# A change to a kernel

A Trainium2 kernel in Tile for eight cores. Each change is traced through the code before it is run; then its result is given, and at the end why.

## The inputs

From the reference program:

~~~python
D_MODEL = 1024
BATCH = 1
SEQ = 1024
DEPTH = 2
N_MIXERS = 2
N_A_LAYERS = (DEPTH + N_MIXERS - 1) // N_MIXERS
N_B_LAYERS = DEPTH // N_MIXERS
SSM_EXPAND = 2
D_INNER = SSM_EXPAND * D_MODEL
HEAD_DIM = 64
N_HEADS = D_INNER // HEAD_DIM
N_GROUPS = 4
HEADS_PER_GROUP = N_HEADS // N_GROUPS
D_STATE = 128
SSM_CONV = 4
CONV_DIM = D_INNER + 2 * N_GROUPS * D_STATE
D_IN_PROJ = 2 * D_INNER + 2 * N_GROUPS * D_STATE + N_HEADS
CHUNK = 128
DT_MIN = 0.001
DT_MAX = 0.1
CONV_KERNEL = 31
D_FF = -(-8 * D_MODEL // (3 * 256)) * 256
EPS = 1e-5
kernel_name = "hybrid_ssd_conformer_trunk"
_drawn_inputs = setup_float32
def setup_float32(seed: int = 0) -> dict:
    key = jax.random.key(0)
    ks = iter(jax.random.split(key, 40))
    def nrm(shape, scale):
        return jax.random.normal(next(ks), shape, jnp.float32) * scale
    na, nb = N_A_LAYERS, N_B_LAYERS
    x = nrm((BATCH, SEQ, D_MODEL), 1.0)
    u = jax.random.uniform(next(ks), (na, N_HEADS), jnp.float32)
    dt0 = jnp.exp(u * (math.log(DT_MAX) - math.log(DT_MIN)) + math.log(DT_MIN))
    dt0 = jnp.maximum(dt0, 1e-4)
    ssm_dt_bias = dt0 + jnp.log(-jnp.expm1(-dt0))
    ssm_a_log = jnp.log(jax.random.uniform(next(ks), (na, N_HEADS), jnp.float32, 1.0, 16.0))
    return {
        "x": x,
        "ssm_norm": 1.0 + nrm((na, D_MODEL), 0.05),
        "ssm_w_in": nrm((na, D_MODEL, D_IN_PROJ), D_MODEL ** -0.5),
        "ssm_conv_w": nrm((na, SSM_CONV, CONV_DIM), SSM_CONV ** -0.5),
        "ssm_conv_b": nrm((na, CONV_DIM), 0.02),
        "ssm_dt_bias": ssm_dt_bias,
        "ssm_a_log": ssm_a_log,
        "ssm_d": 1.0 + nrm((na, N_HEADS), 0.1),
        "ssm_gate_norm": 1.0 + nrm((na, D_INNER), 0.05),
        "ssm_w_out": nrm((na, D_INNER, D_MODEL), D_INNER ** -0.5),
        "cv_norm": 1.0 + nrm((nb, D_MODEL), 0.05),
        "cv_w_pw1": nrm((nb, D_MODEL, 2 * D_MODEL), D_MODEL ** -0.5),
        "cv_b_pw1": nrm((nb, 2 * D_MODEL), 0.02),
        "cv_dw_w": nrm((nb, CONV_KERNEL, D_MODEL), CONV_KERNEL ** -0.5),
        "cv_dw_b": nrm((nb, D_MODEL), 0.02),
        "cv_ln_g": 1.0 + nrm((nb, D_MODEL), 0.05),
        "cv_ln_b": nrm((nb, D_MODEL), 0.02),
        "cv_w_pw2": nrm((nb, D_MODEL, D_MODEL), D_MODEL ** -0.5),
        "cv_b_pw2": nrm((nb, D_MODEL), 0.02),
        "ffn_norm": 1.0 + nrm((DEPTH, D_MODEL), 0.05),
        "ffn_w_gate": nrm((DEPTH, D_MODEL, D_FF), D_MODEL ** -0.5),
        "ffn_w_up": nrm((DEPTH, D_MODEL, D_FF), D_MODEL ** -0.5),
        "ffn_w_down": nrm((DEPTH, D_FF, D_MODEL), D_FF ** -0.5),
        "final_norm": 1.0 + nrm((D_MODEL,), 0.05),
    }
def setup_float32(seed=0):
    import zlib
    import numpy as np
    out = dict(_drawn_inputs(seed))
    spreads = {}
    factors = {'cv_norm': 2.73, 'cv_b_pw1': 6.642, 'cv_dw_b': 11.923, 'cv_ln_b': 7.398, 'cv_b_pw2': 4.492}
    for name, (base, spread) in spreads.items():
        noise = np.random.default_rng([zlib.crc32(name.encode()), seed]).standard_normal(out[name].shape)
        drawn = base * np.exp(spread * noise) if base else spread * noise
        out[name] = __import__('jax').numpy.asarray(drawn.astype(out[name].dtype))
    for name, factor in factors.items():
        out[name] = (out[name] * factor).astype(out[name].dtype)
    return out
def setup_inputs():
    return {k: jnp.asarray(v).astype(jnp.bfloat16) for k, v in setup_float32(0).items()}
~~~

## The kernel

This version passes the check below. Parts that the changes do not touch are left out, as marked.

~~~python
from concourse import mybir
import concourse.bass as bass
BF = mybir.dt.bfloat16
F32 = mybir.dt.float32
AF = mybir.ActivationFunctionType
# ... lines 6 to 13 stand in the diff
    return {
        "cv_dw_w": (None, None, ALL8),
        "cv_dw_b": (None, ALL8),
        "ssm_gate_norm": (None, ALL8),
        "ssm_dt_bias": (None, ALL8),
        "ssm_a_log": (None, ALL8),
        "ssm_d": (None, ALL8),
    }
def kernel(tc, ins, outs):
    nc = tc.nc
    out = outs[0]
    V, S, T, G = nc.vector, nc.scalar, nc.tensor, nc.gpsimd
    pid = nc.sync.partition_id()
    grp = pid // 2
    from contextlib import ExitStack
    with ExitStack() as st:
        const = st.enter_context(tc.sbuf_pool(name="const", bufs=1))
        wring = st.enter_context(tc.sbuf_pool(name="wring", bufs=RING))
        main = st.enter_context(tc.sbuf_pool(name="main", bufs=1))
        ident = const.tile([128, 128], BF, name="ident")
        ones = const.tile([128, 128], BF, name="ones")
        umask = const.tile([128, 128], BF, name="umask")
# ... lines 36 to 43 stand in the diff
            G.tensor_scalar(dst, src, 1.0 / n, EPS, OP.mult, OP.add)
            G.tensor_tensor(dst, dst, mhalf[:, :dst.shape[1]], OP.pow)
        G.affine_select(out=ident[:], in_=ones[:], pattern=[[-1, 128]], compare_op=OP.is_equal, fill=0.0, base=0, channel_multiplier=1)
# ... lines 47 to 55 stand in the diff
        cc_cm = tc.collective(replica_groups=[list(range(8))], shared_outs=[a2a_f[:], cin[:, 32:], cT_f[:]], sems=3)
        cc = cc_cm.__enter__()
# ... lines 58 to 94 stand in the diff
        prow(40, 8, ins["cv_ln_b"][0, :].rearrange("(k p) -> k p", p=128))
        prow(48, 16, ins["cv_b_pw1"][0, :].rearrange("(k p) -> k p", p=128))
# ... lines 97 to 116 stand in the diff
        def ffn_specs(l):
            for c in range(6):
                n = 512 if c < 5 else 256
                for nm, src in (("g", "ffn_w_gate"), ("u", "ffn_w_up")):
                    specs.append(((nm, l, c), ins[src][l, :, c * 512:c * 512 + n].rearrange("(k p) c -> p k c", p=128), (8, n)))
                specs.append((("d", l, c), ins["ffn_w_down"][l, c * 512:c * 512 + n, :].rearrange("(k p) c -> p k c", p=128), (n // 128, 1024)))
        ffn_specs(0)
        for i in range(4):
            specs.append((("p1", i), None, (8, 512)))
        for i in range(2):
            specs.append((("p2", i), ins["cv_w_pw2"][0, i * 512:(i + 1) * 512, :].rearrange("(k p) c -> p k c", p=128), (4, 1024)))
        ffn_specs(1)
# ... lines 129 to 135 stand in the diff
            todo, held[:] = held[:], []
            for p in todo:
                pump(p)
        def pump(pool=None):
            pool = pool or wring
            if nxt[0] >= len(specs):
                return
            if nxt[0] >= gate["limit"]:
                held.append(pool)
                return
            dep = gate["behind"]
            key, ap, shp = specs[nxt[0]]
            nxt[0] += 1
            t = pool.tile([128, shp[0], shp[1]], BF, name="wt", tag="wt")
            pools[key] = pool
            if key[0] == "p1":
                i = key[1]
                for hh in range(2):
                    d = nc.sync.dma_start(out=t[:, :, hh * 256:(hh + 1) * 256],
                                      in_=ins["cv_w_pw1"][0, :, hh * 1024 + i * 256: hh * 1024 + (i + 1) * 256].rearrange("(k p) c -> p k c", p=128))
            else:
                d = nc.sync.dma_start(out=t[:], in_=ap)
            for g in dep:
                tc.add_manual_dep(d.ins, g, mybir.DependencyInfo(mybir.DependencyClass.Sync, mybir.DependencyReason.DATA), reason="weights behind the exchange")
# ... lines 160 to 347 stand in the diff
        a2a_y = a2a_f[:].bitcast(BF)
        pa_cm.close()
        pb = st.enter_context(tc.sbuf_pool(name="pb", bufs=1))
        tw = st.enter_context(tc.sbuf_pool(name="tw", bufs=2))
        pacc = st.enter_context(tc.psum_pool(name="pacc", bufs=1))
        pg = st.enter_context(tc.psum_pool(name="pg", bufs=2))
# ... lines 354 to 361 stand in the diff
        lo = pb.tile([128, 1024], BF, name="lo", tag="lo")
        for hf in range(2):
            hs = slice(hf * 512, (hf + 1) * 512)
            for g in range(4):
                p = pg.tile([128, 512], F32, name="pg_t", tag="g" if g % 2 else "u")
                for k in range(4):
                    kb = 4 * g + k
                    T.matmul(p[:], a2a_y[:, kb // 2, (kb % 2) * 128:(kb % 2) * 128 + 128], W[("wo", g)][:, k, hs], start=(k == 0), stop=(k == 3))
                if g == 3:
                    V.scalar_tensor_tensor(hb[:, hs], p[:], gs[:, g:g + 1], h1[:, hs], OP.mult, OP.add)
                V.scalar_tensor_tensor(h1[:, hs], p[:], gs[:, g:g + 1], xown[:, hs] if g == 0 else h1[:, hs], OP.mult, OP.add)
        for g in range(4):
            done(("wo", g))
        def halfT(hT, i, gcol):
            tp = pg.tile([128, 4, 128], BF, name="tp2", tag="tp", bufs=1)
            for k in range(4):
                T.transpose(tp[:, k, :], hb[:, i * 512 + k * 128:i * 512 + (k + 1) * 128], ident[:])
            V.tensor_tensor(hT[:, 4 * i:4 * i + 4, :], tp[:], bc(prb[:, gcol + 4 * i:gcol + 4 * i + 4], 128), OP.mult)
        def stats(src):
            junk = tw.tile([128, 1024], BF, name="junk2", bufs=1)
            ss = tw.tile([128, 2], F32, name="ss2")
            for i in range(2):
                S.activation(junk[:, i * 512:(i + 1) * 512], src(i), AF.Square, accum_out=ss[:, i:i + 1])
            rr = tw.tile([128, 1], F32, name="rr2")
            G.tensor_tensor(rr[:], ss[:, 0:1], ss[:, 1:2], OP.add)
            rsq(rr[:], rr[:], 1024)
            return rr
        def rbcast(rr):
            dr = tw.tile([128, 128], F32, name="dr2")
            V.tensor_scalar(dr[:], identf[:], rr[:], None, OP.mult)
            rp = pg.tile([128, 128], F32, name="rp2", tag="misc", bufs=1)
            T.matmul(rp[:], onesf[:], dr[:], start=True, stop=True)
            rb = tw.tile([128, 128], F32, name="rb")
            V.tensor_copy(out=rb[:], in_=rp[:])
            return rb
        accv = lambda i: acc[:, i, :]
        def ffn(l, src, seed, late=None):
            hT = tw.tile([128, 8, 128], BF, name="hT")
            for i in range(2):
                halfT(hT, i, 8 + 8 * l)
            rb = rbcast(stats(src))
            pend = []
            def down(items, last):
                for hf in range(2):
                    for (c, hid, nb) in items:
                        for j in range(nb):
                            T.matmul(accv(hf), hid[:, j, :], W[("d", l, c)][:, j, hf * 512:(hf + 1) * 512],
                                     start=False, stop=(c == 5 and j == nb - 1), skip_group_check=True)
                for it in items:
                    done(("d", l, it[0]))
            for c in range(6):
                nb = 4 if c < 5 else 2
                pgt = pg.tile([128, 4, 128], F32, name="pgt", tag="g")
                put = pg.tile([128, 4, 128], F32, name="put", tag="u")
                for nm, p in (("g", pgt), ("u", put)):
                    for j in range(nb):
                        for k in range(8):
                            T.matmul(p[:, j, :], W[(nm, l, c)][:, k, j * 128:(j + 1) * 128], hT[:, k, :], start=(k == 0), stop=(k == 7))
                    done((nm, l, c))
                gt = tw.tile([128, 4, 128], BF, name="gt")
                V.tensor_tensor(gt[:, :nb, :], pgt[:, :nb, :], bcm(rb[:], nb), OP.mult)
                sg = tw.tile([128, 4, 128], BF, name="sg")
                S.activation(sg[:, :nb, :], gt[:, :nb, :], AF.Silu)
                ut = tw.tile([128, 4, 128], BF, name="ut")
                V.tensor_tensor(ut[:, :nb, :], put[:, :nb, :], bcm(rb[:], nb), OP.mult)
                hid = tw.tile([128, 4, 128], BF, name="hid", bufs=3)
                V.tensor_tensor(hid[:, :nb, :], ut[:, :nb, :], sg[:, :nb, :], OP.mult)
                if c == 0 and seed:
                    seed()
                if c == 3 and late:
                    late()
                if 1 <= c <= 4:
                    down([pend.pop(0)], False)
# ... lines 435 to 440 stand in the diff
                T.matmul(accv(hf), ident[:], hb[:, hs], start=True, stop=False, skip_group_check=True)
                T.matmul(accv(hf), ident[:], lo[:, hs], start=False, stop=False, skip_group_check=True)
            for j in range(NT, 31):
                S.activation(dw[:, j - NT, :], ident[:], AF.Copy, scale=prm[:, 64 + j:65 + j])
            G.memset(cin[:, 0:32], 0.0)
        ffn(0, lambda i: h1[:, i * 512:(i + 1) * 512], seed0)
        def take():
            S.copy(hb[:, 0:512], accv(0))
            V.tensor_copy(out=hb[:, 512:1024], in_=accv(1))
        take()
        hT = tw.tile([128, 8, 128], BF, name="hT")
        for i in range(2):
            halfT(hT, i, 24)
        rb = rbcast(stats(accv))
        glu = pb.tile([128, 8, 128], BF, name="glu", tag="glu")
        for i in range(4):
            w = W[("p1", i)]
            pa_t = pg.tile([128, 2, 128], F32, name="pa_t", tag="g")
            pg_t = pg.tile([128, 2, 128], F32, name="pg_t", tag="u")
            for p, off in ((pg_t, 256), (pa_t, 0)):
                for j in range(2):
                    for k in range(8):
                        T.matmul(p[:, j, :], w[:, k, off + j * 128:off + (j + 1) * 128], hT[:, k, :], start=(k == 0), stop=(k == 7))
            done(("p1", i))
            gt = tw.tile([128, 2, 128], F32, name="gtp", tag="gt")
            V.tensor_tensor(gt[:], pg_t[:], bcm(rb[:], 2), OP.mult)
            at = tw.tile([128, 2, 128], F32, name="atp", tag="ut")
            V.tensor_tensor(at[:], pa_t[:], bcm(rb[:], 2), OP.mult)
            sg = tw.tile([128, 2, 128], BF, name="sgp", tag="sg")
            for j in range(2):
                b = 2 * i + j
                S.activation(sg[:, j, :], gt[:, j, :], AF.Sigmoid, bias=prm[:, 56 + b:57 + b])
                V.scalar_tensor_tensor(glu[:, b, :], at[:, j, :], prm[:, 48 + b:49 + b], sg[:, j, :], OP.add, OP.mult)
        inc = cc.remote_dma_broadcast_einops(cin[:, 32:].rearrange("p (r f) -> p r f", r=8), glu[:], remote_sem=cc.sems[1], rearrange="R p S f -> S p R f")
        cc.wait_inc(cc.sems[1], inc, acquire=[cin[:, 32:]])
        for hf in range(2):
            T.matmul(accv(hf), ones[0:1, :], bpw2[0:1, hf * 512:(hf + 1) * 512], start=False, stop=False, skip_group_check=True)
        cvf = pb.tile([128, 8, 70], F32, name="cvf")
        cvb = cvf[:].bitcast(BF)
        dva = pb.tile([128, 2, 512], F32, name="dva", tag="h1")
        dvb = pb.tile([128, 2, 512], BF, name="dvb", tag="lo")
        for hf in range(2):
            base = 2 + hf * 512
            gi = V.tensor_scalar(dva[:, hf, :], cin[:, base:base + 512], prm[:, 64:65], prm[:, 95:96], OP.mult, OP.add)
            if hf == 0:
                landed(gi, GATE2)
            for j in range(1, NT):
                V.scalar_tensor_tensor((dvb if j == NT - 1 else dva)[:, hf, :], cin[:, base + j:base + j + 512], prm[:, 64 + j:65 + j], dva[:, hf, :], OP.mult, OP.add)
        for hf in range(2):
            p = pg.tile([128, 4, 128], F32, name="pcv", tag="g")
            base = 2 + hf * 512
            for tb in range(4):
                for j in range(NT, 31):
                    o = base + tb * 128 + j
                    T.matmul(p[:, tb, :], cin[:, o:o + 128], dw[:, j - NT, :], start=(tb == 0 and j == NT), stop=False)
            for tb in range(4):
                T.matmul(p[:, tb, :], dvb[:, hf, tb * 128:(tb + 1) * 128], ident[:], start=False, stop=(tb == 3))
            S.copy(cvb[:, 4 * hf:4 * hf + 4, 0:128], p[:])
            for tb in range(4):
                V.bn_stats(out=cvf[:, 4 * hf + tb, 64:70], in_=p[:, tb, :])
        inc = cc.remote_dma_broadcast_einops(cT_f[:], cvf[:], remote_sem=cc.sems[2], rearrange="R p S f -> S p R f")
        cc.wait_inc(cc.sems[2], inc, acquire=[cT_f[:]])
        cc_cm.__exit__(None, None, None)
        mv = pb.tile([128, 2], F32, name="mv")
        stt = pb.tile([128, 8, 6], F32, name="stt")
        landed(V.tensor_copy(out=stt[:], in_=cT_f[:, :, 64:70]), 99)
        V.bn_aggr(out=mv[:], in_=stt[:].rearrange("p a b -> p (a b)"))
        rs = pb.tile([128, 1], F32, name="rs")
        rsq(rs[:], mv[:, 1:2], 1)
        xn = pb.tile([128, 8, 128], BF, name="xn", tag="glu")
        cn = pb.tile([128, 8, 128], BF, name="cn", tag="cn")
        cTb = cT_f[:].bitcast(BF)
        for i in range(2):
            V.tensor_scalar(xn[:, 4 * i:4 * i + 4, :], cTb[:, 4 * i:4 * i + 4, 0:128], mv[:, 0:1], rs[:], OP.subtract, OP.mult)
            tp = pg.tile([128, 4, 128], BF, name="tp3", tag="u")
            for k in range(4):
                T.transpose(tp[:, k, :], xn[:, 4 * i + k, :], ident[:])
            for k in range(4):
                kk = 4 * i + k
                S.activation(cn[:, kk, :], tp[:, k, :], AF.Silu, bias=prm[:, 40 + kk:41 + kk], scale=prm[:, 32 + kk:33 + kk])
        for hf in range(2):
            hs = slice(hf * 512, (hf + 1) * 512)
            for k in range(8):
                T.matmul(accv(hf), cn[:, k, :], W[("p2", k // 4)][:, k % 4, hs], start=False, stop=(k == 7), skip_group_check=True)
# ... lines 525 to 528 left out
        def open_gather():
            fin["ev"] = [wring.tile([128, 8, 512], BF, name=f"ev{i}", tag="wt") for i in range(2)]
            fin["cc"] = st.enter_context(tc.collective(replica_groups=[list(range(8))], shared_outs=[e[:] for e in fin["ev"]], sems=2))
# ... lines 532 to 534 left out
        o = pb.tile([128, 1024], BF, name="o", tag="cn")
        for i in range(2):
            V.scalar_tensor_tensor(o[:, i * 512:(i + 1) * 512], accv(i), rr[:], gfin[:, i * 512:(i + 1) * 512], OP.mult, OP.mult)
            inc = cc.remote_dma_broadcast_einops(ev[i][:], o[:, i * 512:(i + 1) * 512], remote_sem=cc.sems[i], repeat="R p f -> S p R f")
            cc.wait_inc(cc.sems[i], inc, acquire=[ev[i][:]])
            nc.sync.dma_start(out=out[0, :, i * 512:(i + 1) * 512].rearrange("(r p) d -> p r d", p=128), in_=ev[i][:])
~~~

## The check

Each version is built for the chip and then run in the instruction-level simulator with its race detector on. The run must end, and the outputs must be finite and agree with the reference within bounds. A version can fail by a data race, a semaphore race, a deadlock, NaN or inf, wrong values, a read of memory that it has not written, or a refusal by the build. The simulator fills memory that was never written with NaN and refuses most reads of bytes that still belong to an earlier tile. Tile gives a tile its slot at its first write; tiles of one tag take their slots in the order in which the code first writes them, while other ready work may be reordered; a deadlock over slots is found when the kernel is built. The race detector takes semaphore waits and drains, with what follows from them, as order. Queue order serves between TensorE's matmuls and transposes, except in the row-tile case below; on another engine it does not order a compute instruction's write after an earlier compute instruction's read, whatever the distance. It also counts as data races, when nothing orders them, two engines on one PSUM bank and 32-partition quadrant, reads included; two matmuls from different row tiles of one tiling mode into one bank and quadrant; and two Pool instructions in which different Q7 cores both read or both write the same 16 partitions, the cores being counted from each operand's start partition. A wait on an engine's compute instruction covers its earlier compute instructions. Most reads of SBUF or PSUM bytes last written under another tensor's name are refused, padding included.

## Change 1, to the kernel above

~~~diff
--- before.py
+++ after.py
@@ -6,8 +6,9 @@
 OP = mybir.AluOpType
 ALL8 = ("core_a", "core_b", "hbm")
 EPS = 1e-5
-RING = 14
-RING2 = 4
+RING = 12
+RING2 = 6
+GATE0 = 16
 GATE1 = 29
 GATE2 = 33
 def input_shard_spec():
@@ -36,8 +37,6 @@
         G.memset(ones[:], 1.0)
         onesf = const.tile([128, 128], F32, name="onesf")
         G.memset(onesf[:], 1.0)
-        mones = const.tile([128, 128], BF, name="mones")
-        G.memset(mones[:], -1.0)
         mhalf = const.tile([128, 128], F32, name="mhalf")
         G.memset(mhalf[:], -0.5)
         def rsq(dst, src, n):
@@ -47,9 +46,8 @@
         identf = const.tile([128, 128], F32, name="identf")
         G.affine_select(out=identf[:], in_=onesf[:], pattern=[[-1, 128]], compare_op=OP.is_equal, fill=0.0, base=0, channel_multiplier=1)
         G.affine_select(out=umask[:], in_=ones[:], pattern=[[1, 128]], compare_op=OP.is_ge, fill=0.0, base=0, channel_multiplier=-1)
-        mneg = const.tile([128, 4, 128], BF, name="mneg")
-        G.memset(mneg[:], 0.0)
-        G.affine_select(out=mneg[:], in_=mneg[:], pattern=[[0, 4], [1, 128]], compare_op=OP.is_ge, fill=-30000.0, base=0, channel_multiplier=-1)
+        low = const.tile([128, 128], BF, name="low")
+        G.affine_select(out=low[:], in_=ones[:], pattern=[[-1, 128]], compare_op=OP.is_gt, fill=0.0, base=0, channel_multiplier=1)
         a2a_f = main.tile([128, 8, 129], F32, name="a2a_f")
         cin = main.tile([128, 32 + 1024], BF, name="cin")
         cT_f = main.tile([128, 8, 70], F32, name="cT_f")
@@ -58,37 +56,47 @@
         x = ins["x"]
         pv = const.tile([128, 128], BF, name="pv")
         V.memset(pv[:], 0.0)
-        def prow(row, n, ap):
-            G.dma_start(out=pv[row:row + n, :], in_=ap)
         wing = ins["ssm_w_in"]
         pa_cm = ExitStack()
         pa = pa_cm.enter_context(tc.sbuf_pool(name="pa", bufs=1))
+        ch = pa_cm.enter_context(tc.sbuf_pool(name="ch", bufs=2))
         ps_cm = tc.sbuf_pool(name="psub", bufs=1)
         psub = ps_cm.__enter__()
         ps1 = pa_cm.enter_context(tc.psum_pool(name="ps1", bufs=2))
         xts = []
         win = psub.tile([128, 8, 772], BF, name="win")
-        def lx(t, eng):
-            xt = psub.tile([128, 1024], BF, name="xt", bufs=5)
-            eng.dma_start(out=xt[:], in_=x[0, t * 128:(t + 1) * 128, :])
+        def lx(t):
+            xt = pa.tile([128, 1024], BF, name="xt", tag="xt", bufs=8)
+            nc.sync.dma_start(out=xt[:], in_=x[0, t * 128:(t + 1) * 128, :])
             xts.append(xt)
         def lw(lo, n, src0):
             nc.sync.dma_start(out=win[:, :, lo:lo + n],
                               in_=wing[0, :, bass.ds(src0, n)].rearrange("(k p) c -> p k c", p=128))
+        lx(0)
         gv = const.tile([8, 128], BF, name="gv")
         nc.sync.dma_start(out=gv[:], in_=ins["ssm_norm"][0, :].rearrange("(k p) -> k p", p=128))
-        for t in range(4):
-            lx(t, nc.sync)
+        for t in range(1, 4):
+            lx(t)
         lw(256, 256, pid * 256 + 2048)
+        lw(512, 128, grp * 128 + 4096)
+        for t in range(4, 8):
+            lx(t)
+        lw(640, 128, grp * 128 + 4608)
+        lw(768, 4, pid * 4 + 5120)
         small = const.tile([128, 3, 4], BF, name="small")
+        for i, nm in enumerate(("ssm_dt_bias", "ssm_a_log", "ssm_d")):
+            nc.sync.dma_start(out=small[:, i, :], in_=ins[nm][0, :].partition_broadcast(128))
+        lw(0, 256, pid * 256)
+        def prow(row, n, ap):
+            nc.sync.dma_start(out=pv[row:row + n, :], in_=ap)
         cb, cw = ins["ssm_conv_b"], ins["ssm_conv_w"]
-        nc.sync.dma_start(out=pv[102:106, :], in_=cw[0, :, bass.ds(pid * 256, 128)])
-        nc.sync.dma_start(out=pv[106:110, :], in_=cw[0, :, bass.ds(pid * 256 + 128, 128)])
-        nc.sync.dma_start(out=pv[110:114, :], in_=cw[0, :, bass.ds(grp * 128 + 2048, 128)])
-        nc.sync.dma_start(out=pv[114:118, :], in_=cw[0, :, bass.ds(grp * 128 + 2560, 128)])
-        nc.sync.dma_start(out=pv[98:100, :], in_=cb[0, bass.ds(pid * 256, 256)].rearrange("(k p) -> k p", p=128))
-        nc.sync.dma_start(out=pv[100:101, :], in_=cb[:, bass.ds(grp * 128 + 2048, 128)])
-        nc.sync.dma_start(out=pv[101:102, :], in_=cb[:, bass.ds(grp * 128 + 2560, 128)])
+        prow(102, 4, cw[0, :, bass.ds(pid * 256, 128)])
+        prow(106, 4, cw[0, :, bass.ds(pid * 256 + 128, 128)])
+        prow(110, 4, cw[0, :, bass.ds(grp * 128 + 2048, 128)])
+        prow(114, 4, cw[0, :, bass.ds(grp * 128 + 2560, 128)])
+        prow(98, 2, cb[0, bass.ds(pid * 256, 256)].rearrange("(k p) -> k p", p=128))
+        prow(100, 1, cb[:, bass.ds(grp * 128 + 2048, 128)])
+        prow(101, 1, cb[:, bass.ds(grp * 128 + 2560, 128)])
         prow(8, 16, ins["ffn_norm"][:, :].rearrange("l (k p) -> (l k) p", p=128))
         prow(24, 8, ins["cv_norm"][0, :].rearrange("(k p) -> k p", p=128))
         prow(32, 8, ins["cv_ln_g"][0, :].rearrange("(k p) -> k p", p=128))
@@ -97,20 +105,7 @@
         prow(64, 31, ins["cv_dw_w"][0, :, :])
         prow(95, 1, ins["cv_dw_b"][:, :])
         prow(96, 2, ins["ssm_gate_norm"][0, :].rearrange("(k p) -> k p", p=128))
-        for t in range(4, 8):
-            lx(t, nc.sync)
-        lw(512, 128, grp * 128 + 4096)
-        lw(640, 128, grp * 128 + 4608)
-        lw(768, 4, pid * 4 + 5120)
-        lw(0, 256, pid * 256)
-        for i, nm in enumerate(("ssm_dt_bias", "ssm_a_log", "ssm_d")):
-            nc.sync.dma_start(out=small[:, i, :], in_=ins[nm][0, :].partition_broadcast(128))
-        gfin = const.tile([128, 1024], BF, name="gfin")
-        nc.sync.dma_start(out=gfin[:], in_=ins["final_norm"][:].partition_broadcast(128))
-        bpw2 = const.tile([1, 1024], BF, name="bpw2")
-        nc.sync.dma_start(out=bpw2[:], in_=ins["cv_b_pw2"][:, :])
         xown = main.tile([128, 1024], BF, name="xown")
-        nc.sync.dma_start(out=xown[:], in_=x[0, bass.ds(pid * 128, 128), :])
         specs = []
         for i in range(4):
             specs.append((("wo", i), ins["ssm_w_out"][0, i * 512:(i + 1) * 512, :].rearrange("(k p) c -> p k c", p=128), (4, 1024)))
@@ -129,7 +124,7 @@
         W = {}
         pools = {}
         nxt = [0]
-        gate = {"limit": GATE1, "behind": []}
+        gate = {"limit": GATE0, "behind": []}
         held = []
         def landed(inst, limit):
             gate["limit"], gate["behind"] = limit, [inst.ins.name]
@@ -160,188 +155,242 @@
             W[key] = t
         def done(key):
             pump(pools[key])
-        for _ in range(RING):
+        for _ in range(4):
             pump()
-        gvp = ps1.tile([128, 8], BF, name="gvp", tag="sm", bufs=1)
-        T.transpose(gvp[:], gv[:], ident[0:8, 0:8])
-        gvb = const.tile([128, 8], BF, name="gvb")
-        V.tensor_copy(out=gvb[:], in_=gvp[:])
-        def params():
-          pvp = ps1.tile([128, 128], BF, name="pvp", tag="tp")
-          T.transpose(pvp[:], pv[:], ident[:])
-          V.tensor_copy(out=prm[:], in_=pvp[:])
-          V.tensor_copy(out=prb[:], in_=pvp[:])
-        prm = const.tile([128, 128], F32, name="prm")
-        prb = const.tile([128, 128], BF, name="prb")
-        Dch = pa.tile([128, 2], F32, name="Dch")
+        nc.sync.dma_start(out=xown[:], in_=x[0, bass.ds(pid * 128, 128), :])
+        for _ in range(RING - 4):
+            pump()
         def bc(ap, n):
             return ap.unsqueeze(2).broadcast_to([ap.shape[0], ap.shape[1], n])
         def bcm(ap, n):
             return ap.unsqueeze(1).broadcast_to([ap.shape[0], n, ap.shape[1]])
-        xT = psub.tile([128, 8, 1024], BF, name="xT")
+        prm = const.tile([128, 128], F32, name="prm")
+        prb = const.tile([128, 128], BF, name="prb")
+        gvb = const.tile([128, 8], BF, name="gvb")
+        Dch = pa.tile([128, 2], F32, name="Dch")
+        xT = [psub.tile([128, 8, 512], BF, name=f"xT{hf}") for hf in range(2)]
         r8 = pa.tile([128, 8], F32, name="r8")
-        rbc = psub.tile([128, 1024], F32, name="rbc")
+        ss8 = pa.tile([128, 8], F32, name="ss8")
+        rbc = [psub.tile([128, 512], F32, name=f"rbc{hf}") for hf in range(2)]
         diag = psub.tile([128, 4, 4, 128], BF, name="diag")
         dD = pa.tile([128, 2, 128], BF, name="dD")
         raw = psub.tile([128, 4, 1028], BF, name="raw")
+        act = [pa.tile([128, 4, 512], BF, name=f"act{hf}") for hf in range(2)]
+        zs = [pa.tile([128, 2, 512], BF, name=f"zs{hf}") for hf in range(2)]
         V.memset(raw[:, :, 0:4], 0.0)
-        for hf in range(2):
+        def square(t):
+            S.activation(raw[:, 3, 4:1028], xts[t][:], AF.Square, accum_out=ss8[:, t:t + 1])
+        def xpose(t):
+            tp = ps1.tile([128, 8, 128], BF, name="tp", tag="e")
+            for k in range(8):
+                T.transpose(tp[:, k, :], xts[t][:, k * 128:(k + 1) * 128], ident[:])
+            V.tensor_tensor(xT[t // 4][:, :, (t % 4) * 128:(t % 4 + 1) * 128], tp[:], bc(gvb[:], 128), OP.mult)
+        def rnorm(hf):
+            hs = slice(4 * hf, 4 * hf + 4)
+            rsq(r8[:, hs], ss8[:, hs], 1024)
+            dr = psub.tile([128, 4, 128], F32, name="dr", bufs=1)
+            G.tensor_tensor(dr[:], bcm(identf[:], 4), bc(r8[:, hs], 128), OP.mult)
+            return dr
+        def rbroad(hf, dr):
             rp = ps1.tile([128, 512], F32, name="rp", tag="sm", bufs=1)
-            for t in range(4 * hf, 4 * hf + 4):
-                tp = ps1.tile([128, 8, 128], BF, name="tp", tag="tp")
-                for k in range(8):
-                    T.transpose(tp[:, k, :], xts[t][:, k * 128:(k + 1) * 128], ident[:])
-                V.tensor_tensor(xT[:, :, t * 128:(t + 1) * 128], tp[:], bc(gvb[:], 128), OP.mult)
-                junk = psub.tile([128, 1024], BF, name="junk", bufs=1)
-                ss = pa.tile([128, 1], F32, name="ss", bufs=2)
-                S.activation(junk[:], xts[t][:], AF.Square, accum_out=ss[:])
-                rsq(r8[:, t:t + 1], ss[:], 1024)
-                dr = psub.tile([128, 128], F32, name="dr", bufs=2)
-                G.tensor_tensor(dr[:], identf[:], r8[:, t:t + 1].broadcast_to([128, 128]), OP.mult)
-                T.matmul(rp[:, (t % 4) * 128:(t % 4 + 1) * 128], onesf[:], dr[:], start=True, stop=True)
-            S.copy(rbc[:, hf * 512:(hf + 1) * 512], rp[:])
-            if hf == 0:
-                params()
-                for b in range(4):
-                    for j in range(4):
-                        V.tensor_scalar(diag[:, b, j, :], ident[:], prm[:, 102 + 4 * b + j:103 + 4 * b + j], None, OP.mult)
-                V.tensor_copy(out=Dch[0:64, :], in_=small[0:64, 2, 0::2])
-                V.tensor_copy(out=Dch[64:128, :], in_=small[64:128, 2, 1::2])
-                for b in range(2):
-                    V.tensor_scalar(dD[:, b, :], ident[:], Dch[:, b:b + 1], None, OP.mult)
-        act = pa.tile([128, 4, 1024], BF, name="act")
-        zs = pa.tile([128, 2, 1024], BF, name="zs")
+            T.matmul(rp[:], onesf[:], dr[:].rearrange("p a b -> p (a b)"), start=True, stop=True)
+            S.copy(rbc[hf][:], rp[:])
+        def params():
+            pvp = ps1.tile([128, 128], BF, name="pvp", tag="tt", bufs=1)
+            T.transpose(pvp[:], pv[:], ident[:])
+            V.tensor_copy(out=prm[:], in_=pvp[:])
+            V.tensor_copy(out=prb[:], in_=pvp[:])
+            for b in range(4):
+                for j in range(4):
+                    V.tensor_scalar(diag[:, b, j, :], ident[:], prm[:, 102 + 4 * b + j:103 + 4 * b + j], None, OP.mult)
+            V.tensor_copy(out=Dch[0:64, :], in_=small[0:64, 2, 0::2])
+            V.tensor_copy(out=Dch[64:128, :], in_=small[64:128, 2, 1::2])
+            for b in range(2):
+                V.tensor_scalar(dD[:, b, :], ident[:], Dch[:, b:b + 1], None, OP.mult)
         def inproj(col, hf):
             p = ps1.tile([128, 512], F32, name="ip", tag="ip")
             for k in range(8):
-                T.matmul(p[:], win[:, k, col:col + 128], xT[:, k, hf * 512:(hf + 1) * 512], start=(k == 0), stop=(k == 7))
+                T.matmul(p[:], win[:, k, col:col + 128], xT[hf][:, k, :], start=(k == 0), stop=(k == 7))
             return p
-        def proj_conv(b, hf):
-            p = inproj((256, 384, 512, 640)[b], hf)
-            V.tensor_tensor(raw[:, b, 4 + hf * 512:4 + (hf + 1) * 512], p[:], rbc[:, hf * 512:(hf + 1) * 512], OP.mult)
+        def evac(b, hf, p):
+            V.tensor_tensor(raw[:, b, 4 + hf * 512:4 + (hf + 1) * 512], p[:], rbc[hf][:], OP.mult)
+        def proj(b, hf):
+            evac(b, hf, inproj((256, 384, 512, 640)[b], hf))
         def conv(b, hf):
             p = ps1.tile([128, 512], F32, name="ip", tag="ip")
             for j in range(4):
                 o = 1 + j + hf * 512
                 T.matmul(p[:], diag[:, b, j, :], raw[:, b, o:o + 512], start=(j == 0), stop=(j == 3))
-            S.activation(act[:, b, hf * 512:(hf + 1) * 512], p[:], AF.Silu, bias=prm[:, 98 + b:99 + b])
+            S.activation(act[hf][:, b, :], p[:], AF.Silu, bias=prm[:, 98 + b:99 + b])
         def zproj(b, hf):
             p = inproj(b * 128, hf)
             zr = psub.tile([128, 512], BF, name="zr", bufs=2)
-            V.tensor_tensor(zr[:], p[:], rbc[:, hf * 512:(hf + 1) * 512], OP.mult)
-            S.activation(zs[:, b, hf * 512:(hf + 1) * 512], zr[:], AF.Silu)
+            V.tensor_tensor(zr[:], p[:], rbc[hf][:], OP.mult)
+            S.activation(zs[hf][:, b, :], zr[:], AF.Silu)
+        gvp = ps1.tile([128, 8], BF, name="gvp", tag="sm", bufs=1)
+        T.transpose(gvp[:], gv[:], ident[0:8, 0:8])
+        V.tensor_copy(out=gvb[:], in_=gvp[:])
+        for t in range(4):
+            square(t)
+            xpose(t)
+        dr0 = rnorm(0)
+        for t in range(4, 8):
+            square(t)
+        p0 = inproj(256, 0)
+        xpose(4)
+        rbroad(0, dr0)
+        p1 = inproj(384, 0)
+        evac(0, 0, p0)
+        xpose(5)
+        evac(1, 0, p1)
+        proj(2, 0)
+        xpose(6)
+        xpose(7)
+        dr1 = rnorm(1)
+        proj(3, 0)
+        rbroad(1, dr1)
         dt = pa.tile([128, 8, 4], F32, name="dt")
-        order = [(b, hf) for hf in range(2) for b in (0, 1, 2, 3)]
-        proj_conv(*order[0])
-        for i in range(1, 8):
-            proj_conv(*order[i])
-            conv(*order[i - 1])
-            if i == 5:
-                dtp = ps1.tile([128, 8, 4], F32, name="dtp", tag="sm", bufs=1)
-                for t in range(8):
-                    for k in range(8):
-                        T.matmul(dtp[:, t, :], xT[:, k, t * 128:(t + 1) * 128], win[:, k, 768:772], start=(k == 0), stop=(k == 7))
-                V.tensor_tensor(dt[:], dtp[:], bc(r8[:], 4), OP.mult)
-                V.tensor_tensor(dt[:], dt[:], bcm(small[:, 0, :], 8), OP.add)
-                S.activation(dt[:], dt[:], AF.Softplus)
-        zproj(0, 0)
-        conv(*order[7])
-        zproj(1, 0)
-        zproj(0, 1)
-        zproj(1, 1)
+        dtp = ps1.tile([128, 8, 4], F32, name="dtp", tag="tt", bufs=1)
+        for t in range(8):
+            for k in range(8):
+                T.matmul(dtp[:, t, :], xT[t // 4][:, k, (t % 4) * 128:(t % 4 + 1) * 128], win[:, k, 768:772], start=(k == 0), stop=(k == 7))
+        V.tensor_tensor(dt[:], dtp[:], bc(r8[:], 4), OP.mult)
+        V.tensor_tensor(dt[:], dt[:], bcm(small[:, 0, :], 8), OP.add)
+        S.activation(dt[:], dt[:], AF.Softplus)
         nea = pa.tile([128, 4], F32, name="nea")
         S.activation(nea[:], small[:, 1, :], AF.Exp)
         V.tensor_scalar(nea[:], nea[:], -1.0, None, OP.mult)
         a = pa.tile([128, 8, 4], BF, name="a")
         V.tensor_tensor(a[:], dt[:], bcm(nea[:], 8), OP.mult)
-        csp = ps1.tile([128, 2, 32], F32, name="csp", tag="sm", bufs=1)
+        aUs = {}
+        def mkaU(z):
+            aUs[z] = pa.tile([128, 4, 128], BF, name="aU", bufs=2)
+            G.tensor_tensor(aUs[z][:], bcm(umask[:], 4), bc(a[:, z, :], 128), OP.mult)
+        for z in range(8):
+            mkaU(z)
+        proj(0, 1)
+        params()
+        csp = ps1.tile([128, 2, 32], F32, name="csp", tag="tt", bufs=1)
         af = a[:].rearrange("p z h -> p (z h)")
-        T.matmul(csp[:, 0, :], umask[:], af, start=True, stop=True)
+        T.matmul(csp[:, 0, :], low[:], af, start=True, stop=True)
         T.matmul(csp[:, 1, :], ones[:], af, start=True, stop=True)
-        cst = pa.tile([128, 2, 32], F32, name="cst")
-        V.tensor_copy(out=cst[:], in_=csp[:])
         dec = pa.tile([128, 2, 32], F32, name="dec")
-        V.tensor_tensor(dec[:, 0, :], cst[:, 1, :], cst[:, 0, :], OP.subtract)
-        V.tensor_copy(out=dec[:, 1, :], in_=cst[:, 1, :])
-        S.activation(dec[:], dec[:], AF.Exp)
-        dtd = pa.tile([128, 32], F32, name="dtd")
-        V.tensor_tensor(dtd[:], dec[:, 0, :], dt[:].rearrange("p z h -> p (z h)"), OP.mult)
+        S.activation(dec[:], csp[:], AF.Exp)
+        E = []
+        def decays(z):
+            e = pa.tile([128, 2, 4, 128], BF, name="E", tag="xt", bufs=8)
+            E.append(e)
+            for i, m in enumerate((ones, low)):
+                if z == 0 and i == 0:
+                    continue
+                p = ps1.tile([128, 512], F32, name="ep", tag="e")
+                T.matmul(p[:], m[:], aUs[z][:].rearrange("p h l -> p (h l)"), start=True, stop=True)
+                S.activation(e[:, i, :, :].rearrange("p h l -> p (h l)"), p[:], AF.Exp)
+        decays(0)
+        decays(1)
+        proj(1, 1)
+        decays(2)
+        decays(3)
+        proj(2, 1)
+        decays(4)
+        decays(5)
+        proj(3, 1)
+        decays(6)
+        decays(7)
+        for b in range(4):
+            conv(b, 0)
+        zproj(0, 0)
+        zproj(1, 0)
         ysf = pa.tile([128, 8, 129], F32, name="ysf")
         ysend = ysf[:].bitcast(BF)
-        ps_cm.__exit__(None, None, None)
-        wring2 = st.enter_context(tc.sbuf_pool(name="wring2", bufs=RING2, reuse_waits="tile", side="right"))
-        for _ in range(RING2):
-            pump(wring2)
-        ch = pa_cm.enter_context(tc.sbuf_pool(name="ch", bufs=2, reuse_waits="tile"))
         ps2 = pa_cm.enter_context(tc.psum_pool(name="ps2", bufs=1))
         ssp = ps1.tile([128, 8], F32, name="ssp", tag="sm", bufs=1)
-        Sb = Sf = None
         h4 = lambda ap: ap.rearrange("p (h c) -> p h c", h=4)
-        for z in range(8):
-            zz = slice(z * 128, (z + 1) * 128)
+        stg = {}
+        car = {}
+        def part1(z):
+            hf, o = z // 4, (z % 4) * 128
+            A = act[hf]
+            zz = slice(o, o + 128)
             hz = slice(z * 4, z * 4 + 4)
-            aU = ch.tile([128, 4, 128], BF, name="aU", bufs=3)
-            G.tensor_tensor(aU[:], bcm(umask[:], 4), bc(a[:, z, :], 128), OP.mult)
-            tt = ps1.tile([128, 3, 128], BF, name="tt", tag="tp")
+            tt = ps1.tile([128, 3, 128], BF, name="tt", tag="tt", bufs=1)
             for i in range(3):
-                T.transpose(tt[:, i, :], act[:, i, zz], ident[:])
-            btok = ch.tile([128, 128], BF, name="btok")
-            S.copy(btok[:], tt[:, 2, :])
+                T.transpose(tt[:, i, :], A[:, i, zz], ident[:])
+            cbp = ps2.tile([128, 128], F32, name="cbp", tag="cb")
+            T.matmul(cbp[:], A[:, 2, zz], A[:, 3, zz], start=True, stop=True)
+            cbs = ch.tile([128, 128], BF, name="cbs")
+            V.tensor_tensor(cbs[:], cbp[:], umask[:], OP.mult)
+            xdt = ch.tile([128, 4, 64], BF, name="xdt")
             xv = tt[:, 0:2, :].rearrange("p b (h c) -> p (b h) c", h=2)
-            xd = ch.tile([128, 4, 64], BF, name="xd")
-            V.tensor_tensor(xd[:], xv, bc(dtd[:, hz], 64), OP.mult)
-            xdt = ch.tile([128, 4, 64], BF, name="xdt")
-            for h in range(4):
-                S.activation(xdt[:, h, :], xv[:, h, :], AF.Copy, scale=dt[:, z, h:h + 1])
-            cbp = ps2.tile([128, 128], F32, name="cbp", tag="cb")
-            T.matmul(cbp[:], act[:, 2, zz], act[:, 3, zz], start=True, stop=True)
-            cbs = ch.tile([128, 128], BF, name="cbs")
-            S.copy(cbs[:], cbp[:])
+            V.tensor_tensor(xdt[:], xv, bc(dt[:, z, :], 64), OP.mult)
+            btok = xd = Cx = None
+            if z < 7:
+                btok = ch.tile([128, 128], BF, name="btok")
+                S.copy(btok[:], tt[:, 2, :])
+                xd = ch.tile([128, 4, 64], BF, name="xd")
+                G.tensor_tensor(xd[:], xdt[:], bc(dec[:, 0, hz], 64), OP.mult)
+            MT = ch.tile([128, 4, 128], BF, name="MT")
+            V.tensor_tensor(MT[:], E[z][:, 1, :, :], bcm(cbs[:], 4), OP.mult)
             if z > 0:
-                csb = ps1.tile([128, 4, 128], F32, name="csb", tag="ip")
-                T.matmul(csb[:], ones[:], aU[:], start=True, stop=True)
-                E1 = ch.tile([128, 4, 128], BF, name="E1")
-                S.activation(E1[:], csb[:], AF.Exp)
                 Cx = ch.tile([128, 4, 128], BF, name="Cx")
-                V.tensor_tensor(Cx[:], E1[:], bcm(act[:, 3, zz], 4), OP.mult)
-            dif = ps1.tile([128, 4, 128], F32, name="dif", tag="ip")
-            T.matmul(dif[:], ones[:], aU[:], start=True, stop=False)
-            T.matmul(dif[:], ident[:], mneg[:], start=False, stop=False)
-            for h in range(4):
-                T.matmul(dif[:, h, :], aU[:, h, :], mones[:], start=False, stop=(h == 3))
-            E2 = ch.tile([128, 4, 128], BF, name="E2")
-            S.activation(E2[:], dif[:], AF.Exp)
-            MT = ch.tile([128, 4, 128], BF, name="MT")
-            V.tensor_tensor(MT[:], E2[:], bcm(cbs[:], 4), OP.mult)
-            yp = ps2.tile([128, 2, 128], F32, name="yp", tag="y")
+                V.tensor_tensor(Cx[:], E[z][:, 0, :, :], bcm(A[:, 3, zz], 4), OP.mult)
+            stg[z] = (A, zz, xdt, btok, xd, MT, Cx)
+        def part2(z):
+            A, zz, xdt, btok, xd, MT, Cx = stg.pop(z)
+            if z < 7:
+                stp = ps2.tile([128, 256], F32, name="stp", tag="st")
+                T.matmul(stp[:], btok[:], xd[:].rearrange("p h c -> p (h c)"), start=True, stop=True)
+            yp = ps1.tile([128, 2, 128], F32, name="yp", tag="e")
             for b in range(2):
-                T.matmul(yp[:, b, :], dD[:, b, :], act[:, b, zz], start=True, stop=False)
+                T.matmul(yp[:, b, :], dD[:, b, :], A[:, b, zz], start=True, stop=False)
                 for h in (2 * b, 2 * b + 1):
                     o = yp[(h % 2) * 64:(h % 2) * 64 + 64, b, :]
                     T.matmul(o, xdt[:, h, :], MT[:, h, :], start=False, stop=(z == 0))
                     if z > 0:
-                        T.matmul(o, Sb[:, h * 64:(h + 1) * 64], Cx[:, h, :], start=False, stop=True)
+                        T.matmul(o, car["Sb"][:, h * 64:(h + 1) * 64], Cx[:, h, :], start=False, stop=True)
             if z < 7:
-                stp = ps2.tile([128, 256], F32, name="stp", tag="st")
-                T.matmul(stp[:], btok[:], xd[:].rearrange("p h c -> p (h c)"), start=True, stop=True)
                 Sn = ch.tile([128, 256], F32, name="Sn")
                 if z == 0:
                     V.tensor_copy(out=Sn[:], in_=stp[:])
                 else:
-                    V.tensor_tensor(Sn[:], S1[:], stp[:], OP.add)
+                    V.tensor_tensor(Sn[:], car["S1"][:], stp[:], OP.add)
                 Sb = ch.tile([128, 256], BF, name="Sb")
-                G.tensor_copy(out=Sb[:], in_=Sn[:])
+                S.copy(Sb[:], Sn[:])
+                car["Sb"] = Sb
                 if z < 6:
                     S1 = ch.tile([128, 256], F32, name="S1")
                     hn = slice(z * 4 + 4, z * 4 + 8)
                     G.tensor_tensor(h4(S1[:]), h4(Sn[:]), bc(dec[:, 1, hn], 64), OP.mult)
+                    car["S1"] = S1
             yg = ch.tile([128, 2, 128], BF, name="yg")
-            V.tensor_tensor(yg[:], yp[:], zs[:, :, zz], OP.mult)
+            V.tensor_tensor(yg[:], yp[:], zs[z // 4][:, :, zz], OP.mult)
             sq = ch.tile([128, 2, 128], BF, name="sq")
-            V.tensor_tensor(sq[:], yg[:], yg[:], OP.mult)
+            S.activation(sq[:], yg[:], AF.Square)
             for b in range(2):
-                V.tensor_scalar(ysend[:, z, b * 128:(b + 1) * 128], yg[:, b, :], prm[:, 96 + b:97 + b], None, OP.mult)
+                S.activation(ysend[:, z, b * 128:(b + 1) * 128], yg[:, b, :], AF.Copy, scale=prm[:, 96 + b:97 + b])
+            car["sq", z] = sq
+        def part3(z):
+            sq = car.pop(("sq", z))
+            for b in range(2):
                 T.matmul(ssp[:, z:z + 1], sq[:, b, :], ones[:, 0:1], start=(b == 0), stop=(b == 1))
+        fill = [lambda: conv(0, 1), lambda: conv(1, 1), lambda: conv(2, 1), lambda: conv(3, 1), lambda: zproj(0, 1), lambda: zproj(1, 1)]
+        part1(0)
+        for z in range(8):
+            if z < 4:
+                fill.pop(0)()
+            if z + 1 < 8:
+                part1(z + 1)
+            if z >= 3 and fill:
+                fill.pop(0)()
+                if not fill:
+                    ps_cm.__exit__(None, None, None)
+                    wring2 = st.enter_context(tc.sbuf_pool(name="wring2", bufs=RING2, reuse_waits="tile", side="right"))
+                    for _ in range(RING2):
+                        pump(wring2)
+            part2(z)
+            if z:
+                part3(z - 1)
+        part3(7)
         V.tensor_copy(out=ysf[:, :, 128], in_=ssp[:])
         inc = cc.remote_dma_broadcast_einops(a2a_f[:], ysf[:], remote_sem=cc.sems[0], rearrange="R p S f -> S p R f")
         cc.wait_inc(cc.sems[0], inc, acquire=[a2a_f[:]])
@@ -354,8 +403,10 @@
         acc = pacc.tile([128, 2, 512], F32, name="acc")
         NT = 9
         dw = pb.tile([128, 31 - NT, 128], BF, name="dw")
+        gfin = pb.tile([128, 1024], BF, name="gfin")
+        bpw2 = pb.tile([1, 1024], BF, name="bpw2")
         gs = pb.tile([128, 4], F32, name="gs")
-        V.tensor_reduce(out=gs[:], in_=a2a_f[:, :, 128:129].rearrange("p (g t) o -> p g (t o)", t=2), axis=mybir.AxisListType.X, op=OP.add)
+        landed(V.tensor_reduce(out=gs[:], in_=a2a_f[:, :, 128:129].rearrange("p (g t) o -> p g (t o)", t=2), axis=mybir.AxisListType.X, op=OP.add), GATE1)
         rsq(gs[:], gs[:], 512)
         h1 = pb.tile([128, 1024], F32, name="h1", tag="h1")
         hb = pb.tile([128, 1024], BF, name="hb")
@@ -435,6 +486,8 @@
                 pend.append((c, hid, nb))
             down(pend, True)
         def seed0():
+            nc.sync.dma_start(out=gfin[:], in_=ins["final_norm"][:].partition_broadcast(128))
+            nc.sync.dma_start(out=bpw2[:], in_=ins["cv_b_pw2"][:, :])
             V.tensor_tensor(lo[:], h1[:], hb[:], OP.subtract)
             for hf in range(2):
                 hs = slice(hf * 512, (hf + 1) * 512)
~~~

### Trace

1. The diff, hunk by hunk.
 - Constants: `RING` 14→12, `RING2` 4→6, new `GATE0 = 16`.
 - Const pool: `mones` and `mneg` go; `low` [128,128] BF arrives.
 - Loads: eight `xt` slots in `pa`; `ch` opens before `psub`; parameter rows move to the sync queue; `gfin` and `bpw2` leave const.
 - Gate: initial limit `GATE0`; 4 pumps, `xown`, 8 pumps.
 - Front: `xT`, `rbc`, `act`, `zs` are split in halves; squares use `raw[:, 3, 4:1028]` as junk; PSUM tags become `e`, `sm`, `tt`, `ip`.
 - Scan: all decays precomputed into `E` (tag `xt`); each chunk is cut into `part1/2/3`; `psub` closes inside the loop.
 - Tail: `gfin`, `bpw2` live in `pb` and load in `seed0`; the `gs` reduce calls `landed(..., GATE1)`.

2. SBUF at the widest point, bytes per partition.
 - const: seven 256 B tiles, four of 512, `small` and `gvb` at 32 = 3904.
 - wring: 12·8192 = 98304. main: 4128+2112+2240+2048 = 10528.
 - pa: 16384 (`xt`) + 8192 + 4096 + 4128 + 2048 (`aU`) + 512 + 256 + 128 + 64 + four of 32 = 35936.
 - ch: 2·7168 = 14336.
 - psub: 12352+16384+4096+4096+8224+2048+2048 = 49248.
 - Sum 212256. The Trainium skill's SBUF page gives 224−16 KiB, about 212992. The old layout sums to 9024+114688+10528+17920+60512 = 212672 and built, so the new one, 416 less, fits.

3. After `psub` closes: 163008 + `wring2` 49152 = 212160, and `wring2` on the right starts at 163840 if the limit is 212992, above `ch`. In the tail 161888 + `pb` 24544 + `tw` 17536 = 203968. All fit.

4. PSUM banks. `ps1`: `e` 2, `ip` 2, `sm` 1, `tt` 1. `ps2`: `cb`, `st`, one each. Total 8. `tp` is 8·128·2 = 2048 B, one bank. First-write order for `tt` is `dtp`, `pvp`, `csp`, then eight `tt`. For `sm` it is `gvp`, two `rp`, `ssp`. Each predecessor's readers are emitted before the successor's write.

5. Slots of `aU`: `for z in range(8): mkaU(z)` runs with `bufs=2`. Does the write of `aU` 2 wait on something behind it? It waits for `decays(0)`, on TensorE, which needs `aU` 0, an `e` bank and nothing later from Pool. `E` 0 needs `xt` 0, whose readers `square(0)` and `xpose(0)` are earlier. The next Pool work is `xd` in `part1(0)`, emitted after all decays, and no decay needs it. Pool stalls but no cycle forms.

6. Shared `xt` tag: both shapes take 2048 B, and eight loads fill eight slots. `E` z follows `xt` z. `decays(0)` skips `i == 0`, so `E[0][:, 0]` is unwritten. Its only reader is `Cx`, under `if z > 0`. `part1(0)` reads `E[0][:, 1, :, :]`, which is written.

7. `raw` as junk: ScalarE writes row 3, columns 4..1027; VectorE later writes them through `evac(3, 0)` and `evac(3, 1)`. Columns 0..3 keep the memset. `conv(3, 0)` reads columns 1..515, `conv(3, 1)` 513..1027; both ranges lie inside what the memset and the two evacuations wrote. Same tensor, so the dependency tracking orders ScalarE and VectorE.

8. Front order. `p0` and `p1` hold both `ip` slots; `proj(2, 0)` needs `evac(0, 0)`, which needs `rbc[0]`. That comes from `rbroad(0, dr0)`, emitted before `p1`. `dr` has one slot; `rnorm(1)` follows `rbroad(0, dr0)`. The fp32 matmul fills 512 columns, one bank. `onesf` against the diagonal gives `r8` at column a·128+b. Closed.

9. Decay values. `low` keeps p−j > 0, so `low[k,m]` is 1 for k>m. `csp[:, 0]` is then the sum over k>m, equal to total minus inclusive cumsum; `csp[:, 1]` is the total. One exp replaces the subtraction. In `decays`, `low` against `aU` gives the sum of `a[k]` for m<k≤l, the old cs[l]−cs[m]; for l<m it gives 0, exp 1. The mask is now `cbs = cbp * umask`, zero for l<m. Exponents are never positive, so no inf. `xd = xdt·dec0` equals the former `xv·dt·dec0`.

10. Engine legality. Pool operands `xdt`, `dec`, `identf`, `r8`, `Sn` are all in SBUF. `cbs` and `xdt` on VectorE take one PSUM input each. VectorE and ScalarE both read the `tt` bank; the two reads are of one tile, for which Tile serialises a same-bank pair. New ScalarE forms are copies, squares and a scaled copy.

11. Chunk loop by hand.
 - z=0: `conv(0, 1)`, `part1(1)`, `part2(0)`. z=1, 2: `conv(1, 1)`, `conv(2, 1)`.
 - z=3: `conv(3, 1)` precedes `part1(4)`, which needs `act[1]`; then `zproj(0, 1)`.
 - z=4: `part1(5)`, `zproj(1, 1)`, list empty, `psub` closes, then `part2(4)` reads `zs[1]`.
 - z=7: no `part1`; `part2(7)`, `part3(6)`, `part3(7)`.
 After the close nothing touches `win`, `xT`, `rbc`, `diag`, `raw`, `zr`.

12. `ch` slots. At most chunks z and z+1 are open: `part1(z+2)` comes after `part2(z)`. `sq` z+2 is written after `part3(z)` is emitted. `S1` made at z≤5 is read at z+1≤6; `Sb` of 6 is read at 7. At z=7 `btok`, `xd` are None and unused.

13. `yp` groups: b=0 ends before b=1's `start=True` clears the bits, which keeps data, per the Trainium skill's PSUM page. The `ssp` columns work the same way: each column's group closes before the next opens. All these matmuls have K=128, so no different row tiles meet.

14. Weight ring. Indices 0–11 go to wring; at the close 12–15 go to wring2 and two are held at limit 16. `landed(..., GATE1)` pumps 16, 17 (`g4`, `u4`) behind the reduce. The four `wo` dones pump 18–21, so all of layer 0 exists before `ffn(0)`. Its dones take 22–28: `p1`, `p2`, and `g` of layer 1. Then 29 is held. With the `p1` dones 15 are held; `GATE2` pumps 29–32 and limit 99 eleven more, 33–43. The two `p2` dones pump 44 and 45, the last, and every key is loaded before its use. No load waits for an exchange that itself needs it.

15. `gfin`, `bpw2`: both are fully written by sync DMAs in `seed0`. `bpw2` is read after the `cin` exchange, `gfin` at the end. They are now `pb` tiles over released `pa` bytes, and the first write carries the release wait. Lines 525–528 and 532–534 are left out, but the names remain. `prow` is defined before its first call, and `pid` belongs to sync, which issues those loads.

16. `ev` in the smaller wring: at c==3 of layer 1 at most eight weight tiles are live, so at least four of twelve wring slots are free or freeing. Where `open_gather` is called is left out; the printed lines show no shortage.

17. Weighing. No fault was followed to a failure. The riskiest accesses are the `aU` writes ahead of the decays, closed by `decays` needing nothing further from Pool, and the space margin, closed by 212256 against the old 212672. A residual risk lies in unseen builder limits. The forecast is a pass.

Verdict before the run: it passes the check (chance of passing: 82 in 100).

### Result

The version passed the check.

## Why change 1 passed

A near version was refused by the build:

~~~text
ValueError: Not enough space for pool "psub" with 50.09375 kb per partition, max_allocated=0 in MemoryType.SB. There was 35.65625 kb per partition left
Pool allocated at kernel.py:80
~~~

From that version to this one:

~~~diff
--- before.py
+++ after.py
@@ -7,6 +7,6 @@
 ALL8 = ("core_a", "core_b", "hbm")
 EPS = 1e-5
-RING = 13
-RING2 = 5
+RING = 12
+RING2 = 6
 GATE0 = 16
 GATE1 = 29
@@ -106,6 +106,4 @@
         prow(95, 1, ins["cv_dw_b"][:, :])
         prow(96, 2, ins["ssm_gate_norm"][0, :].rearrange("(k p) -> k p", p=128))
-        gfin = const.tile([128, 1024], BF, name="gfin")
-        bpw2 = const.tile([1, 1024], BF, name="bpw2")
         xown = main.tile([128, 1024], BF, name="xown")
         specs = []
@@ -160,6 +158,4 @@
         for _ in range(4):
             pump()
-        nc.sync.dma_start(out=gfin[:], in_=ins["final_norm"][:].partition_broadcast(128))
-        nc.sync.dma_start(out=bpw2[:], in_=ins["cv_b_pw2"][:, :])
         nc.sync.dma_start(out=xown[:], in_=x[0, bass.ds(pid * 128, 128), :])
         for _ in range(RING - 4):
@@ -184,6 +180,5 @@
         V.memset(raw[:, :, 0:4], 0.0)
         def square(t):
-            junk = psub.tile([128, 1024], BF, name="junk", bufs=1)
-            S.activation(junk[:], xts[t][:], AF.Square, accum_out=ss8[:, t:t + 1])
+            S.activation(raw[:, 3, 4:1028], xts[t][:], AF.Square, accum_out=ss8[:, t:t + 1])
         def xpose(t):
             tp = ps1.tile([128, 8, 128], BF, name="tp", tag="e")
@@ -270,5 +265,5 @@
         aUs = {}
         def mkaU(z):
-            aUs[z] = pa.tile([128, 4, 128], BF, name="aU", bufs=3)
+            aUs[z] = pa.tile([128, 4, 128], BF, name="aU", bufs=2)
             G.tensor_tensor(aUs[z][:], bcm(umask[:], 4), bc(a[:, z, :], 128), OP.mult)
         for z in range(8):
@@ -409,4 +404,6 @@
         NT = 9
         dw = pb.tile([128, 31 - NT, 128], BF, name="dw")
+        gfin = pb.tile([128, 1024], BF, name="gfin")
+        bpw2 = pb.tile([1, 1024], BF, name="bpw2")
         gs = pb.tile([128, 4], F32, name="gs")
         landed(V.tensor_reduce(out=gs[:], in_=a2a_f[:, :, 128:129].rearrange("p (g t) o -> p g (t o)", t=2), axis=mybir.AxisListType.X, op=OP.add), GATE1)
@@ -490,4 +487,6 @@
             down(pend, True)
         def seed0():
+            nc.sync.dma_start(out=gfin[:], in_=ins["final_norm"][:].partition_broadcast(128))
+            nc.sync.dma_start(out=bpw2[:], in_=ins["cv_b_pw2"][:, :])
             V.tensor_tensor(lo[:], h1[:], hb[:], OP.subtract)
             for hf in range(2):
~~~

The tightest place is SBUF space while `psub` is open above `const`, `wring`, `main`, `pa` and `ch`. The deciding rule, shown by the message, is that a pool's whole size must fit in what the open pools leave.

The near version's `psub` held `win` 12352, `xT` 16384, `rbc` 4096, `diag` 4096, `raw` 8224, `zr` 2048, `dr` 2048 and `junk` 2048: 51296 bytes, exactly the refused 50.09375 kb. The 35.65625 kb left are 36512 bytes, so 14784 were missing.

The lines that differ save 15360:
- `RING = 12` instead of 13: 8192
- `gfin` and `bpw2` moved out of `const`, which stays open: 4096
- `aU` with `bufs=2` instead of 3: 1024
- squares written to `raw[:, 3, 4:1028]`, with no `junk`: 2048

`psub` then needs 49248 of 49824 bytes, 576 spare. Each saving exceeds 576, so all four are needed.

None of them breaks the data. `evac(3, hf)` rewrites row 3 of `raw` before `conv(3, hf)` reads it. The third `aU` waits only for `decays(0)`, which needs no later Pool work. `gfin` and `bpw2` now lie in `pb`, opened after `pa_cm.close()` has released the front-phase pools.

On a chip. No chip run of this version is shown, and a pass in the simulator leaves that open.

The trace in hindsight. The forecast was right. Step 2 decided it: its 49248 for `psub` plus a `junk` of 2048 is the message's 51296. Its printed tiles sum to 212256, which leaves 736 under 212992; the message gives 576, so 160 bytes are not visible in the printed lines or lie in the limit, and the skill page's figure is only approximate there. The pass in the simulator settles the doubts over the two-slot `aU`, the reuse of `raw` and the weight gate. Step 16 rests on left-out lines for where `open_gather` is called.

To carry over. When a kernel rewrite keeps more pools open together, add up every pool's slots in bytes at the widest point, and check that scratch reused to save space is rewritten before its real reader.
